# A change to a kernel

A Trainium2 kernel in raw Bass. Each change is traced through the code before it is run; then its result is given, and at the end why.

## The inputs

From the reference program:

~~~python
D_MODEL = 1024
BATCH = 1
SEQ = 256
DEPTH = 2
CTX_LEN = 256
GRID_W = 64
D_MIX = D_MODEL
DIFF_HEADS = 4
DIFF_HEAD_DIM = 32
DIFF_V_DIM = 2 * DIFF_HEAD_DIM
DIFF_WIDTH = DIFF_HEADS * DIFF_V_DIM
HGRN_HEADS = 4
HGRN_K = 128
HGRN_V = 128
HGRN_WIDTH = HGRN_HEADS * HGRN_V
HGRN_CHUNK = 32
SWA_Q_HEADS = 4
SWA_KV_HEADS = 2
SWA_GROUP = SWA_Q_HEADS // SWA_KV_HEADS
SWA_HEAD_DIM = 64
SWA_WIDTH = SWA_Q_HEADS * SWA_HEAD_DIM
WINDOW = 128
Q_BLOCK = 128
D_FF = 2816
N_EXPERTS = 8
TOP_K = 2
ROPE_BASE = 10000.0
NORM_EPS = 1e-6
IN_SIZES = (DIFF_WIDTH,) * 3 + (HGRN_WIDTH,) * 5 + (SWA_WIDTH, SWA_KV_HEADS * SWA_HEAD_DIM, SWA_KV_HEADS * SWA_HEAD_DIM)
D_IN = sum(IN_SIZES)
N_DENSE = (DEPTH + 1) // 2
N_MOE = DEPTH // 2
F32 = jnp.float32
kernel_name = 'hymba_style_diffusion_hybrid_trunk'
_drawn_inputs = setup_inputs
def setup_inputs(seed: int = 0) -> dict:
    key = jax.random.key(seed)
    ks = jax.random.split(key, 24)
    nrm = lambda k, shape, s: jax.random.normal(k, shape, F32) * s
    gain = lambda k, shape: 1.0 + 0.02 * jax.random.normal(k, shape, F32)
    return {
        'x': nrm(ks[0], (BATCH, SEQ, D_MODEL), 1.0),
        'c': nrm(ks[1], (BATCH, D_MODEL), 1.0),
        'ctx': nrm(ks[2], (BATCH, CTX_LEN, D_MODEL), 1.0),
        'c_ctx': nrm(ks[3], (D_MODEL,), 1.0),
        'ada_w': nrm(ks[4], (DEPTH, D_MODEL, 6 * D_MODEL), 0.5 * D_MODEL ** -0.5),
        'ada_b': nrm(ks[5], (DEPTH, 6 * D_MODEL), 0.02),
        'norm_mix_g': gain(ks[6], (DEPTH, D_MODEL)),
        'norm_ffn_g': gain(ks[7], (DEPTH, D_MODEL)),
        'w_in': nrm(ks[8], (DEPTH, D_MODEL, D_IN), D_MODEL ** -0.5),
        'w_out': nrm(ks[9], (DEPTH, D_MIX, D_MODEL), D_MIX ** -0.5),
        'diff_qk_norm_g': gain(ks[10], (DEPTH, 2, DIFF_HEAD_DIM)),
        'diff_lambda': nrm(ks[11], (DEPTH, 4, DIFF_HEAD_DIM), 0.1),
        'diff_subln_g': gain(ks[12], (DEPTH, DIFF_V_DIM)),
        'hgrn_lb_logits': nrm(ks[13], (2, DEPTH, HGRN_WIDTH), 0.5),
        'hgrn_norm_g': gain(ks[14], (DEPTH, HGRN_V)),
        'swa_qk_norm_g': gain(ks[15], (DEPTH, 2, SWA_HEAD_DIM)),
        'swa_sink': nrm(ks[16], (DEPTH, SWA_Q_HEADS), 0.5),
        'ffn_w1': nrm(ks[17], (N_DENSE, D_MODEL, D_FF), D_MODEL ** -0.5),
        'ffn_w3': nrm(ks[18], (N_DENSE, D_MODEL, D_FF), D_MODEL ** -0.5),
        'ffn_w2': nrm(ks[19], (N_DENSE, D_FF, D_MODEL), D_FF ** -0.5),
        'moe_router': nrm(ks[20], (N_MOE, D_MODEL, N_EXPERTS), D_MODEL ** -0.5),
        'moe_w1': nrm(ks[21], (N_MOE, N_EXPERTS, D_MODEL, D_FF), D_MODEL ** -0.5),
        'moe_w3': nrm(ks[22], (N_MOE, N_EXPERTS, D_MODEL, D_FF), D_MODEL ** -0.5),
        'moe_w2': nrm(ks[23], (N_MOE, N_EXPERTS, D_FF, D_MODEL), D_FF ** -0.5),
    }
def setup_inputs(seed=0):
    import zlib
    import numpy as np
    out = dict(_drawn_inputs(seed))
    spreads = {}
    factors = {'norm_mix_g': 6.389,
     'norm_ffn_g': 3.872,
     'diff_qk_norm_g': 8.0,
     'diff_lambda': 2.712,
     'diff_subln_g': 50.52,
     'hgrn_lb_logits': 8.0,
     'hgrn_norm_g': 6.904,
     'swa_qk_norm_g': 8.0,
     'swa_sink': 8.0}
    for name, (base, spread) in spreads.items():
        noise = np.random.default_rng([zlib.crc32(name.encode()), seed]).standard_normal(out[name].shape)
        drawn = base * np.exp(spread * noise) if base else spread * noise
        out[name] = jnp.asarray(drawn.astype(out[name].dtype))
    for name, factor in factors.items():
        out[name] = (out[name] * factor).astype(out[name].dtype)
    return out
~~~

## The kernel

This version passes the check below. Parts that the changes do not touch are left out, as marked.

~~~python
from contextlib import ExitStack
import math
import numpy as np
import concourse.bass as bass
import concourse.mybir as mybir
F32 = mybir.dt.float32
U8 = mybir.dt.uint8
BF16 = mybir.dt.bfloat16
I32 = mybir.dt.int32
ALU = mybir.AluOpType
ACT = mybir.ActivationFunctionType
AX = mybir.AxisListType
P = 128
D = 1024
KC = D // P
NT = 4
CTX_TILES, LAT_TILES = (0, 1), (2, 3)
DEPTH = 2
D_IN = 3840
D_FF = 2816
FC = D_FF // P
N_EXP = 8
EPS = 1e-6
GRID_W = 64
WINDOW = 128
NH = 4
C_AQK, C_AV, C_BQ, C_BI, C_BFF, C_BFB, C_BG, C_C = 0, 512, 768, 1280, 1792, 2304, 2816, 3328
LEVELS = [1, 2, 4, 8, 16, 32, 64]
FT = [(0, 512), (512, 512), (1024, 512), (1536, 512), (2048, 512), (2560, 256)]
K_ID, K_TRI, K_ONE, K_IOTA, K_C32, K_S32, K_C64, K_S64, K_SWA, K_REV, K_SELT, K_E12, K_SEL8 = range(13)
K_WIDTH = {K_ID: 128, K_TRI: 128, K_ONE: 128, K_IOTA: 128, K_C32: 64, K_S32: 64, K_C64: 128,
           K_S64: 128, K_SWA: 256, K_REV: 16, K_SELT: 256, K_E12: 24, K_SEL8: 8}
K_AT = {k: sum(K_WIDTH[j] for j in range(k)) for k in K_WIDTH}
K_ALL = sum(K_WIDTH.values())
def constants():
    k = np.zeros((P, K_ALL), np.float32)
    def put(name, a):
        a = np.asarray(a, np.float32)
        k[:a.shape[0], K_AT[name]:K_AT[name] + a.shape[1]] = a
# ... lines 40 to 62 left out
    put(K_REV, np.broadcast_to(np.tile(8.0 - np.arange(8), 2), (P, 16)))
# ... lines 64 to 77 left out
def bc(ap, axis, n):
    ap = ap.unsqueeze(axis)
    shape = list(ap.shape)
    shape[axis] = n
    return ap.to_broadcast(shape)
def trunk(nc, t):
    ctx = ExitStack()
    with ctx:
        def sb(name, shape, dt=F32):
            return ctx.enter_context(nc.sbuf_tensor(name, shape, dt))
        sems = {}
        def S(name):
            if name not in sems:
                sems[name] = ctx.enter_context(nc.semaphore(name))
            return sems[name]
        X = sb("X", [P, NT, D])
        GATE = sb("GATE", [P, 2, 2, D])
        K = sb("K", [P, K_ALL])
        BYTES = sb("BYTES", [P, 1792], U8)
        M8 = BYTES[:, 0:len(LEVELS) * P].rearrange("p (n t) -> p n t", t=P)
        ARENA = sb("ARENA", [P, 161 * 256])
        MT = sb("MT", [P, DEPTH, 6, KC, 2])
        SC = sb("SC", [P, KC, 32])
        VECS = sb("VECS", [P, 48])
        GMIX = VECS[:, 0:16].rearrange("p (l k) -> p l k", l=DEPTH)
        GFFN = VECS[:, 16:32].rearrange("p (l k) -> p l k", l=DEPTH)
        LBL = VECS[:, 32:48].rearrange("p (d l h) -> p d l h", d=2, l=DEPTH)
        QKG = sb("QKG", [P, DEPTH, 2, 32])
        SUBG = sb("SUBG", [P, DEPTH, 64])
        HNG = sb("HNG", [P, DEPTH, 128])
        SQKG = sb("SQKG", [P, DEPTH, 2, 64])
        SINK = sb("SINK", [P, DEPTH, NH])
        NSINK = sb("NSINK", [P, DEPTH, NH])
        LBT = sb("LBT", [P, 6, 2, NH])
        LAM = sb("LAM", [P, DEPTH, 6])
        ROUT = sb("ROUT", [P, KC, N_EXP])
        NEGH = sb("NEGH", [P, 64])
        STAT = sb("STAT", [P, 3, 96])
        PS = ctx.enter_context(nc.psum_tensor("PS", [P, 8, 512], F32))
        def B(i):
            return PS[:, i, :]
        def kc(name, w=None):
            return K[:, K_AT[name]:K_AT[name] + (w or K_WIDTH[name])]
        ident = kc(K_ID)
        def A(at, *shape):
            n = int(np.prod(shape))
            a = int(at * 256)
            v = ARENA[:, a:a + n]
            names = "abcde"[:len(shape)]
            if len(shape) == 1:
                return v
            return v.rearrange(f"p ({' '.join(names)}) -> p {' '.join(names)}", **dict(zip(names[1:], shape[1:])))
        ST = A(100, NH, 512)
        Q = A(16, NH, 512)
        QP = [A(32, NH, 512), A(24, NH, 512)]
        KE = [A(40, NH, 512), A(48, NH, 512)]
        FG = [A(56, NH, 512), A(64, NH, 512)]
        TB = [A(108, 1024), A(112, 1024)]
        KEX = A(116, NH, 512)
        SST = A(56, 3, 2, NH, P)
        KDT = A(68, 2, NH, P)
        V = A(72, NT, 512)
        G = A(80, NT, 512)
        AQK = A(88, NT, 512)
        AV = A(96, NT, 256)
        CQKV = A(100, NT, 512)
        MIXAC = A(88, NT, 512)
        MIXB = A(16, NT, 512)
        XN = A(24, NT, D)
        HT = A(0, KC, 512)
        TMP = A(108, NT, 512)
        TMP2 = A(116, NT, 512)
        QKT = A(108, 4, 512)
        CT = A(116, 3, 512)
        AST = A(122, 6, 32, 2)
        EX = A(24, 4, 2, 512)
        AT = A(124, 2, 512)
        SQ = A(124, NT, 256)
        SQJ = A(40, NT, 512)
        SQX = [A(0, NT, D), A(93, NT, D), A(93, NT, D), A(20, NT, D)]
        LAMV = A(68, DEPTH, 4, 32)
        ROWS = A(57, P)
        MASKF = A(60, len(LEVELS) * P)
        YT = A(24, 2, 512)
        ADAB = [A(124, 512), A(101, 512)]
        MROW = [A(126, 512), A(103, 512)]
        def parts(at, kib, *shape):
            v = ARENA[:, 256 * at:256 * (at + kib)].bitcast(BF16).rearrange(
                "p (h a b) -> p h a b", h=2, b=shape[-1])
            return v[:, 0], v[:, 1]
        ACTH, ACTL = parts(16, 44, FC, 512)
        HTH, HTL = parts(113, 16, KC, 512)
        MTH, MTL = parts(0, 16, KC, 512)
        WSPLIT = [parts(61 + 16 * i, 16, KC, 512) for i in range(2)]
        HSPLIT = [parts(145 + 8 * i, 8, KC // 2, 512) for i in range(2)]
        UT = A(93, 4, 512)
        FTMP = A(61, 8, 512)
        in_layer0 = {
            "proj_mm": 8 * NT, "proj_act": 5 * NT, "proj_dve": 3 * NT,
            "qk_sq": 2, "qk_ss": 2, "qk_ms": 2, "qk_rstd": 2, "qk_x": 1 + NT, "qk_gained": 4, "qk_turned": 12,
            "qk_rotated": 4,
            "s_kt": 6, "s_kd": 6, "s_kv": 6, "s_st": 6 * NH, "s_o": NT, "s_sq": NT * NH, "t_tp": 7,
            "t_act": 4, "t_dve": 3, "dp_x": NT, "o_gated": 2 * NT,
            "o_added": 2 * NT, "out_mm": 2 * NT}
        for p in range(2):
            in_layer0.update({f"h{p}_mm": 1 + len(LEVELS), f"h{p}_taken": 1 + len(LEVELS), f"h{p}_keys": 2 * len(LEVELS)})
            for d in range(2):
                in_layer0.update({f"h{d}{p}_qp": 1, f"h{d}{p}_upd": 3 * len(LEVELS)})
        for step in ("s", "mx", "nb", "exp", "r", "ratio", "p", "pt", "at", "pv", "o"):
            in_layer0["a_" + step] = 2 * NH * NT
        def since(L, name):
            return L * in_layer0[name]
        RAW_AT = {"R0": A(129, KC, 512), "R1": A(145, KC, 512), "E0": A(40, KC, 512), "E1": A(72, KC, 512),
                  "E2": A(24, KC, 512),
                  "H0": A(129, KC // 2, 512), "H1": A(137, KC // 2, 512)}
        BLOCKS = {"R0": (0, 1), "R1": (2, 3), "E0": (4,), "E1": (5,), "E2": (6,), "H0": (0,), "H1": (1,)}
        free = {6: ("norm_tp", KC)}
        loads = {place: 0 for place in RAW_AT}
        slot_users = {"W": [], "H": []}
        items = {}
        def rows_of(v):
            return v.rearrange("p k n -> p (k n)").rearrange("p (c n) -> p c n", n=D)
        def item(key, place, pieces, used, split=False, part=lambda v: v):
            loads[place] += 16 * len(pieces)
            it = dict(place=place, full=loads[place], raw=part(RAW_AT[place]),
                      place_free=sorted({free[b] for b in BLOCKS[place] if b in free}),
                      loads=[(ada_view(RAW_AT[place]) if where == "ada" else
                              RAW_AT[place][:, :, where] if where else rows_of(part(RAW_AT[place])), src)
                             for where, src in pieces])
            items[key] = it
            for b in BLOCKS[place]:
# ... lines 209 to 221 left out
        def cols(w, a, n):
            return w.rearrange("(k p) n -> p k n", p=P)[:, :, a:a + n]
        def proj_units(L):
            out = []
            lat = LAT_TILES if L == DEPTH - 1 else range(NT)
            for key, kind, c0, w, eng in (
                    ("aqk", "N", C_AQK, 512, "dve"), ("c", "N", C_C, 512, "dve"),
                    ("bff", "T", C_BFF, 512, "act"), ("bfb", "T", C_BFB, 512, "act"),
                    ("bq", "T", C_BQ, 512, "act"), ("av", "N", C_AV, 256, "dve"),
                    ("bi", "N", C_BI, 512, "act"), ("bg", "N", C_BG, 512, "act")):
                for u in (lat if key == "bg" else range(4)):
                    out.append((key, u, kind, c0, w, eng))
            return out
        def ada_view(v):
            return v.rearrange("p k n -> p (k n)").rearrange("p (k n) -> p k n", n=2048)
        def ada_item(L, j, place):
            i, kk = divmod(j, 4)
            src = t["ada_w"][L].rearrange("(k p) n -> p k n", p=P)[:, 2 * kk:2 * kk + 2, 2048 * i:2048 * i + 2048]
            item(("ada", L, j), place, [("ada", src)], ("ada_mm", 12 * L + j + 1))
        SPLIT_ITEMS = [(w, n) for n in range(len(FT)) for w in ("w1", "w3")] + [("w2", n) for n in range(6)]
        ADA_CHUNKS = {40 * (j + 1) // 12: j for j in range(12)}
        FFN_LOADS = [(4 * (m - 2) + 1, 0, key) for m, key in enumerate(SPLIT_ITEMS)]
        FFN_LOADS += [(0 if j == 0 else 40 * j // 12, 1, ("ada", 1, j)) for j in range(12)]
        FFN_LOADS = [key for _, _, key in sorted(FFN_LOADS, key=lambda load: load[:2])]
        for L in range(DEPTH):
# ... lines 247 to 286 left out
        def raw_full(eng, key):
            it = items[key]
            eng.wait_ge(S(f"ring_full_{it['place']}"), it["full"])
            return it["raw"]
        def act_split(act, key):
            it, raw = items[key], raw_full(act, key)
            if it["slot_free"]:
                act.wait_ge(S(it["slot_free"][0]), it["slot_free"][1])
            act.activation(it["hi"], raw, ACT.Copy).then_inc(S("split_hi"), 1)
        def dve_split(dve, key):
            it = items[key]
            dve.wait_ge(S("split_hi"), it["number"])
            dve.tensor_tensor(it["lo"], it["raw"], it["hi"], ALU.subtract).then_inc(S("split_lo"), 1)
        def pe_parts(pe, key):
            it = items[key]
            pe.wait_ge(S("split_lo"), it["number"])
            return it["hi"], it["lo"]
        def gate(L, which, r):
            return GATE[:, which, r, :] if L == 0 else GATE[:, 0, 1 - which, :]
        ENG = ("pe", "act", "dve", "pool")
        stage_count = {e: 0 for e in ENG}
        def stage_end(eng, me):
            eng.drain().then_inc(S(f"{me}_stage_done"), 1)
            stage_count[me] += 1
            for other in ENG:
                if other != me:
                    eng.wait_ge(S(f"{other}_stage_done"), stage_count[me])
        def rng(L):
            return (0, 1) if L < DEPTH - 1 else (1,)
        def tiles(L):
            return range(NT) if L < DEPTH - 1 else LAT_TILES
        block = ctx.enter_context(nc.Block())
        ADA_ACC = 7
        def ada_steps(L, i):
            turned = [("turned", 0, 0)]
            if i == 0:
                return turned
            return turned + [("gate", 2 * (i - 1) + half, r) for half in range(2) for r in rng(L)]
        def ada_bank(L, i):
            return 7 if (L, i) in ((0, 1), (0, 2)) else 6
        ada_first, count = {}, 0
        for L in range(DEPTH):
# ... lines 329 to 331 left out
        def ada_end(L, i):
            return ada_first[L, i] + len(ada_steps(L, i))
# ... lines 334 to 353 left out
        def act_ada_row(act, L, i):
            act.wait_ge(S("ada_mm"), 12 * L + 4 * i + 4)
            if 3 * L + i >= 1:
                act.wait_ge(S("ada_spread"), ada_first[L, i])
            act.activation(MROW[L], B(ADA_ACC), ACT.Copy).then_inc(S("ada_row"), 1)
        def pe_ada_spread(pe, L, i, step):
            kind, g, r = ada_steps(L, i)[step]
# ... lines 361 to 373 left out
        def dve_ada_cp(dve, L, i, step):
            kind, g, r = ada_steps(L, i)[step]
            b = ada_bank(L, i)
            dve.wait_ge(S("ada_spread"), ada_first[L, i] + step + 1)
            if kind == "gate":
                half = g % 2
                dve.tensor_copy(gate(L, i - 1, r)[:, 512 * half:512 * half + 512], B(b)).then_inc(S("ada_cp"), 1)
                return
            src = B(b)[:, 0:32].rearrange("p (c m h r) -> p m h c r", c=4, m=2, h=2)
            for m in {0: (0, 1), 1: (3,), 2: (4,)}[i]:
                ins = dve.tensor_copy(MT[:, L, m, :, :].rearrange("p (h c) r -> p h c r", h=2), src[:, m % 2])
            ins.then_inc(S("ada_cp"), 1)
        def dve_ada_gain(dve, L, m):
            g = {1: GMIX, 4: GFFN}[m]
            dve.wait_ge(S("ada_cp"), ada_first[L, 0 if m == 1 else 2] + 1)
            dve.scalar_tensor_tensor(out=MT[:, L, m, :, :], in0=MT[:, L, m, :, :], scalar=1.0, in1=bc(g[:, L, :], 2, 2),
                                     op0=ALU.add, op1=ALU.mult).then_inc(S("ada_gained"), 1)
        def norm_tiles(L, which):
            return list(range(NT)) if which == 0 else list(tiles(L))
        def act_squares(act, v):
            L, which = divmod(v, 2)
            tt = norm_tiles(L, which)
            for j, x in enumerate(tt):
                if v == 0 and x % 2 == 0:
                    act.wait_ge(S("ctx_loaded" if x == 0 else "x_loaded"), 16)
                if v == 2:
                    act.wait_ge(S("ffn_added"), 2 * x + 2)
                if which == 1:
                    act.wait_ge(S("o_added"), since(L, "o_added") + len(tt) + j + 1)
                act.activation(SQX[v][:, x, :], X[:, x, :], ACT.Square,
                               accum_out=STAT[:, 0, x:x + 1]).then_inc(S("norm_ss"), 1)
        def turn_bank(v, k):
            return (0, 1, 2, 3, 5, 0, 1, 2)[k] if v == 0 else k % 4
# ... lines 407 to 423 left out
        def pool_norm(pool, v):
            n, (L, which) = "norm_", divmod(v, 2)
            tt = norm_tiles(L, which)
            a, b = tt[0], tt[-1] + 1
            pool.wait_ge(S(n + "ss"), 4 * v + len(tt))
            if v == 0:
                pool.wait_ge(S("filled"), 2)
            pool.tensor_scalar(STAT[:, 1, a:b], STAT[:, 0, a:b], 1.0 / D, EPS, ALU.mult, ALU.add).then_inc(S(n + "ms"), 1)
            pool.wait_ge(S(n + "ms"), v + 1)
            pool.tensor_tensor(STAT[:, 2, a:b], STAT[:, 1, a:b], NEGH[:, 0:b - a], ALU.pow).then_inc(S(n + "rstd"), 1)
# ... lines 434 to 467 left out
        FIRST = 6 * NT
        FILL_BANKS = (7, 6)
        def proj_places(L):
            seen = {"act": 0, "dve": 0}
            for n, (key, u, kind, c0, w, eng) in enumerate(proj_units(L)):
                i = seen[eng]
                seen[eng] += 1
                bank = FILL_BANKS[(n - FIRST) % 2] if n >= FIRST else i % 4 if eng == "act" else 4 + i % 3
                yield key, u, kind, w, eng, bank, i
        ADA_IN_PROJ = {}
        for j in range(4, 12):
            ADA_IN_PROJ.setdefault((2, 3, 4, 5, 8, 9, 10, 11)[j - 4], []).append(("mm", j))
        for i, at in ((1, (6, 6, 6, 7, 7)), (2, (16, 16, 17, 17, 18))):
            for step in range(5):
                ADA_IN_PROJ.setdefault(at[step], []).append(("spread", i, step))
        def proj_part(L, key, u, w):
            late = L == DEPTH - 1 and (key == "bq" or key in ("aqk", "c") and u in CTX_TILES)
            return slice(256, 512) if late else slice(0, 512 if key in ("bff", "bfb", "bq") else w)
        def pe_proj_mm(pe, L, n, k):
            key, u, kind, w, eng, bank, i = list(proj_places(L))[n]
            slot, part = items[key, L]["raw"], proj_part(L, key, u, w)
            if kind == "T":
                mm = pe.matmul(B(bank)[:, part], slot[:, k, P * u:P * u + P], HT[:, k, part], start=k == 0, stop=k == KC - 1)
            else:
                mm = pe.matmul(B(bank)[:, part], HT[:, k, P * u:P * u + P], slot[:, k, part], start=k == 0, stop=k == KC - 1)
            if k == KC - 1:
                mm.then_inc(S("proj_mm"), 1)
# ... lines 495 to 508 left out
        def gate_units(L):
            return len(proj_units(L)) - FIRST - NT
        def pe_proj_fill(pe, L, step):
            j, k = divmod(step, KC)
            if k == 0:
                key, u, kind, w, eng, bank, i = list(proj_places(L))[FIRST + j]
                if key == "bi" and u == 0 or key == "bg" and u == proj_units(L)[-1][1] - (NT if L == 0 else 2) + 1:
                    raw_full(pe, (key, L))
                if j == 1:
                    pe.wait_ge(S("t_act"), since(L, "t_act") + 4)
                if j >= 2:
                    pe.wait_ge(S("proj_act"), since(L, "proj_act") + i - 1)
            pe_proj_mm(pe, L, FIRST + j, k)
        def act_proj_one(act, L, n):
            key, u, kind, w, eng, bank, i = list(proj_places(L))[n]
            act.wait_ge(S("proj_mm"), since(L, "proj_mm") + n + 1)
            if key == "bq":
                part = proj_part(L, key, u, w)
                act.activation(Q[:, u, part], B(bank)[:, part], ACT.Silu).then_inc(S("proj_act"), 1)
            elif key in ("bi", "bg"):
                act.activation((V if key == "bi" else G)[:, u, :], B(bank),
                               ACT.Copy if key == "bi" else ACT.Silu).then_inc(S("proj_act"), 1)
            else:
                d = 0 if key == "bff" else 1
                act.activation(FG[d][:, u, :], B(bank), ACT.Sigmoid)
                act.activation(KE[d][:, u, :], B(bank), ACT.Sigmoid, scale=-1.0).then_inc(S("proj_act"), 1)
        def act_proj_first(act, L):
            if L == 0:
                act_ada_row(act, 0, 1)
            for n in range(2 * NT, 5 * NT):
                if L == 0 and n == 3 * NT:
                    act_ada_row(act, 0, 2)
                act_proj_one(act, L, n)
        def dve_proj_one(dve, L, n):
            key, u, kind, w, eng, bank, i = list(proj_places(L))[n]
            part = proj_part(L, key, u, w)
            dve.wait_ge(S("proj_mm"), since(L, "proj_mm") + n + 1)
            dve.tensor_copy({"aqk": AQK, "c": CQKV, "av": AV}[key][:, u, part], B(bank)[:, part]).then_inc(S("proj_dve"), 1)
        def dve_proj_first(dve, L):
            for n in range(2 * NT):
# ... lines 549 to 589 left out
        def pool_qk(pool, L):
# ... lines 591 to 598 left out
            for x in LAT_TILES:
                for src, dim, g, kcos, ksin in ((AQK[:, x, :], 32, 16, K_C32, K_S32),
# ... lines 601 to 615 left out
                    pool.wait_ge(S(n + "turned"), since(L, n + "turned") + k)
                    pool.tensor_tensor(src, TMP[:, x, 0:w], TMP2[:, x, 0:w], ALU.add).then_inc(S(n + "rotated"), 1)
                    pool.wait_ge(S(n + "rotated"), since(L, n + "rotated") + k // 3)
        PAIRS = [slice(0, 2), slice(2, 4)]
        def first_query(L):
            return 256 if L == DEPTH - 1 else 0
        def dve_gates(dve, L):
            dve.wait_ge(S("proj_act"), since(L, "proj_act") + 2 * NH)
            for d in range(2):
                for h in range(NH):
                    dve.tensor_scalar(FG[d][:, h, :], FG[d][:, h, :], LBT[:, 5, d, h:h + 1], LBT[:, 4, d, h:h + 1],
                                      ALU.mult, ALU.add)
                    dve.tensor_scalar(KE[d][:, h, :], KE[d][:, h, :], LBT[:, 5, d, h:h + 1], None, ALU.mult)
        def hgrn_queries(eng, L, d, p):
            a = first_query(L)
            eng.tensor_tensor(QP[d][:, PAIRS[p], a:], Q[:, PAIRS[p], a:], FG[d][:, PAIRS[p], a:],
                              ALU.mult).then_inc(S(f"h{d}{p}_qp"), 1)
        def hgrn_double(eng, L, d, p, n_level):
            n, m, a = f"h{d}{p}_", LEVELS[n_level], first_query(L)
            def totals(level):
                flat = FG[d].rearrange("p a b -> p (a b)") if level % 2 == 0 else TB[d]
                w = NH * 512 // LEVELS[level] if level < len(LEVELS) else NH * NT
                return flat[:, w // 2 * p:w // 2 * (p + 1)]
            tv = totals(n_level).rearrange("p (g b h) -> p g b h", g=2, h=2)
            early, late = (0, 1) if d == 0 else (1, 0)
            qv = QP[d][:, PAIRS[p], a:].rearrange("p g (b h m) -> p g b h m", h=2, m=m)[:, :, :, late, :]
            kv = KE[d][:, PAIRS[p], :].rearrange("p g (b h m) -> p g b h m", h=2, m=m)[:, :, :, early, :]
            eng.wait_ge(S(f"h{p}_mm"), since(L, f"h{p}_mm") + n_level + 2)
            eng.wait_ge(S(n + "qp"), since(L, n + "qp") + 1)
            if n_level:
                eng.wait_ge(S(n + "upd"), since(L, n + "upd") + 3 * n_level)
            for g in range(2):
                qt = tv[:, g, a // (2 * m):, early]
                ins = eng.tensor_tensor(qv[:, g], qv[:, g], bc(qt, 2, m), ALU.mult)
            ins.then_inc(S(n + "upd"), 1)
            for g in range(2):
                ins = eng.tensor_tensor(kv[:, g], kv[:, g], bc(tv[:, g, :, late], 2, m), ALU.mult)
            ins.then_inc(S(n + "upd"), 1)
            new = totals(n_level + 1).rearrange("p (g b) -> p g b", g=2)
            eng.tensor_tensor(new, tv[:, :, :, 0], tv[:, :, :, 1], ALU.mult).then_inc(S(n + "upd"), 1)
        SIDE = NH * 512
        def crossed_queries(h, x, m):
            a = 256 * 24 + 512 * h + P * x
            v = ARENA[:, a:a + 2 * (SIDE + m)].rearrange("p (g w) -> p g w", g=2)[:, :, 0:P]
            return v.rearrange("p g (b two m) -> p b g two m", two=2, m=m)[:, :, :, 0, :]
        def act_cross_keys(act, L, n_level, p):
            a, m = first_query(L), LEVELS[n_level]
            if n_level:
                act.wait_ge(S(f"h{p}_mm"), since(L, f"h{p}_mm") + n_level + 1)
            for d in range(2):
                if n_level:
                    act.wait_ge(S(f"h{d}{p}_upd"), since(L, f"h{d}{p}_upd") + 3 * n_level)
                def halves(v):
                    return v[:, PAIRS[p], a:].rearrange("p g (b h m) -> p g b h m", h=2, m=m)[:, :, :, d, :]
                act.activation(halves(KEX), halves(KE[d]), ACT.Copy).then_inc(S(f"h{p}_keys"), 1)
        def level_bank(n_level, p):
            return 2 * ((2 * (n_level + 1) + p) % 3)
        def pe_levels(pe, L):
            ts = list(tiles(L))
            for n_level in range(-1, len(LEVELS)):
                for p in range(2):
                    if n_level >= 0:
                        for d in range(2):
                            n = f"h{d}{p}_"
                            if n_level == 0:
                                pe.wait_ge(S(n + "qp"), since(L, n + "qp") + 1)
                            else:
                                pe.wait_ge(S(n + "upd"), since(L, n + "upd") + 3 * n_level)
                        pe.wait_ge(S(f"h{p}_keys"), since(L, f"h{p}_keys") + 2 * n_level + 2)
                    at = 2 * (n_level + 1) + p
                    if at >= 3:
                        pe.wait_ge(S(f"h{1 - p}_taken"), since(L, f"h{1 - p}_taken") + (at - 3) // 2 + 1)
                    for h in range(2 * p, 2 * p + 2):
                        bank = B(level_bank(n_level, p) + h % 2)
                        for x in ts:
                            c = slice(P * x, P * x + P)
                            if n_level < 0:
                                pe.matmul(bank[:, c], KE[0][:, h, c], Q[:, h, c], start=True, stop=False)
                                mm = pe.matmul(bank[:, c], KE[1][:, h, c], Q[:, h, c], start=False, stop=True)
                                continue
                            mm = pe.matmul(bank[:, c], KEX[:, h, c], crossed_queries(h, x, LEVELS[n_level]), start=True, stop=True)
                    mm.then_inc(S(f"h{p}_mm"), 1)
                    w = KC * gate_units(L)
                    for step in range(w * at // 16, w * (at + 1) // 16):
                        pe_proj_fill(pe, L, KC * NT + step)
        def act_levels(act, L):
            taken = 0
            for n_level in range(len(LEVELS)):
                for p in range(2):
                    act_cross_keys(act, L, n_level, p)
                    done = KC * gate_units(L) * (2 * n_level + p + 1) // 16 // KC
                    while taken < done:
                        act_proj_one(act, L, FIRST + NT + taken)
                        taken += 1
            for j in range(taken, gate_units(L)):
                act_proj_one(act, L, FIRST + NT + j)
        def dve_take(dve, L, p, n_level):
            ts = list(tiles(L))
            a, nt = P * ts[0], len(ts)
            bank = level_bank(n_level, p)
            dve.wait_ge(S(f"h{p}_mm"), since(L, f"h{p}_mm") + n_level + 2)
            src = PS[:, bank:bank + 2, a:].rearrange("p g (x t) -> p g x t", t=P)
            dst = ST[:, PAIRS[p], a:].rearrange("p g (x t) -> p g x t", t=P)
            if n_level < 0:
                ins = dve.tensor_tensor(dst, src, bc(bc(ident, 1, nt), 1, 2), ALU.mult)
            else:
                dve.wait_ge(S(f"h{p}_taken"), since(L, f"h{p}_taken") + n_level + 1)
                ins = dve.copy_predicated(dst, bc(bc(M8[:, n_level, :], 1, nt), 1, 2), src)
            ins.then_inc(S(f"h{p}_taken"), 1)
        DVE_SIDES, POOL_SIDES = (0, 1), ()
        def dve_levels(dve, L):
            for p in range(2):
                for d in DVE_SIDES:
                    hgrn_queries(dve, L, d, p)
            for p in range(2):
                dve_take(dve, L, p, -1)
            for n_level in range(len(LEVELS)):
                for p in range(2):
                    for d in DVE_SIDES:
                        hgrn_double(dve, L, d, p, n_level)
                for p in range(2):
                    dve_take(dve, L, p, n_level)
        def pool_levels(pool, L):
            for p in range(2):
                for d in POOL_SIDES:
                    hgrn_queries(pool, L, d, p)
            for n_level in range(len(LEVELS)):
                for p in range(2):
                    for d in POOL_SIDES:
                        hgrn_double(pool, L, d, p, n_level)
        def pe_mix(pe, L):
            pe_norm(pe, L, 0)
            pe_proj_first(pe, L)
            pe_qkt(pe, L)
            pe_att(pe, L)
        def act_mix(act, L):
            act_norm(act, L, 0)
            act_proj_first(act, L)
            act_qkt(act, L)
            act_att(act, L)
        def dve_mix(dve, L):
            dve_norm(dve, L, 0)
            dve_proj_first(dve, L)
            dve_qkt(dve, L)
            dve_att(dve, L)
        ORDER = [(0, 1, 2, 3), (1, 0, 3, 2)]
        def pe_states(pe, L):
# ... lines 763 to 779 left out
            pe.wait_ge(S(n + "st"), since(L, n + "st") + 6 * NH)
            for j, x in enumerate(tiles(L)):
                c = slice(P * x, P * x + P)
                for h in range(NH):
                    o = B(j)[:, P * h:P * h + P]
                    v = V[:, x, P * h:P * h + P]
                    pairs = [(ST[:, h, c], v)]
                    for d in range(2):
                        i = ORDER[d].index(x)
# ... lines 789 to 793 left out
        def act_states(act, L):
            n = "s_"
            rows, nt = out_rows(L)
            for i in range(3):
                for d in range(2):
# ... lines 799 to 801 left out
                    act.activation(KDT[:, d, :, :], B(4 * (i % 2) + d).rearrange("p (h k) -> p h k", k=P),
                                   ACT.Copy).then_inc(S(n + "kd"), 1)
            for j in range(nt):
                act.wait_ge(S(n + "o"), since(L, n + "o") + j + 1)
# ... lines 806 to 833 left out
        def pool_states(pool, L):
            nt = out_rows(L)[1]
            for n, dim, a, ready in (("dp_", 64, 0, L + 1), ("s_", 128, 48, since(L, "s_sq") + NH * nt)):
                pool.wait_ge(S("dp_ss" if n == "dp_" else "s_sq"), ready)
                b = a + NH * nt
                pool.tensor_scalar(STAT[:, 1, a:b], STAT[:, 0, a:b], 1.0 / dim, EPS, ALU.mult, ALU.add).then_inc(S(n + "ms"), 1)
                pool.wait_ge(S(n + "ms"), L + 1)
                pool.tensor_tensor(STAT[:, 2, a:b], STAT[:, 1, a:b], NEGH[:, 0:b - a], ALU.pow).then_inc(S(n + "rstd"), 1)
        def out_rows(L):
            ts = list(tiles(L))
            return slice(ts[0], ts[-1] + 1), len(ts)
# ... lines 845 to 867 left out
        def units(L):
            return [(kind, h, x) for x in tiles(L) for h in range(NH) for kind in "DW"]
        def keys(x):
            return 256 if x in CTX_TILES else 512
        def pe_qkt(pe, L):
            n = "t_"
            pe.wait_ge(S("qk_rotated"), since(L, "qk_rotated") + 4)
            pe.wait_ge(S("proj_act"), since(L, "proj_act") + 3 * NT)
            pe.wait_ge(S("proj_dve"), since(L, "proj_dve") + 3 * NT)
            if L == 0:
                pe.wait_ge(S("ada_cp"), ada_end(0, 2))
            for b in range(7):
                for x in range(NT):
                    src = AQK[:, x, P * b:P * b + P] if b < 4 else CQKV[:, x, P * (b - 4):P * (b - 3)]
                    mm = pe.transpose(B(b)[:, P * x:P * x + P], src, ident)
                mm.then_inc(S(n + "tp"), 1)
        def act_qkt(act, L):
            for b in range(0, 7, 2):
                act.wait_ge(S("t_tp"), since(L, "t_tp") + b + 1)
                act.activation(QKT[:, b, :] if b < 4 else CT[:, b - 4, :], B(b), ACT.Copy).then_inc(S("t_act"), 1)
        def dve_qkt(dve, L):
            for b in range(1, 7, 2):
                dve.wait_ge(S("t_tp"), since(L, "t_tp") + b + 1)
                dve.tensor_copy(QKT[:, b, :] if b < 4 else CT[:, b - 4, :], B(b)).then_inc(S("t_dve"), 1)
        def fill_range(L, s):
            total, steps = KC * (NT - 1), len(units(L)) + 3
            return range(KC + total * s // steps, KC + total * (s + 1) // steps)
        def pe_att(pe, L):
# ... lines 896 to 900 left out
            for s in range(len(us) + 3):
# ... lines 902 to 923 left out
                if 2 <= s < len(us) + 2:
                    u = s - 2
                    pe.wait_ge(S(n + "p"), since(L, n + "p") + u + 1)
                    if u >= 1:
                        pe.wait_ge(S(n + "at"), since(L, n + "at") + u)
                    for k in range(keys(us[u][2]) // P):
                        mm = pe.transpose(B(4)[:, P * k:P * k + P], EX[:, u % 4, 0, P * k:P * k + P], ident)
                    mm.then_inc(S(n + "pt"), 1)
                if s >= 3:
                    u = s - 3
                    kind, h, x = us[u]
                    pe.wait_ge(S(n + "at"), since(L, n + "at") + u + 1)
                    if u >= 1:
                        pe.wait_ge(S(n + "o"), since(L, n + "o") + u)
# ... lines 938 to 942 left out
        def act_att(act, L):
            n, us = "a_", units(L)
            act_proj_one(act, L, FIRST)
            for s in range(len(us) + 3):
                if s < len(us):
# ... lines 948 to 957 left out
                    else:
                        act.activation(AST[:, 3, s, 0:1], SINK[:, L, h:h + 1], ACT.Exp, bias=AST[:, 1, s, 0:1])
                        ins = act.activation(EX[:, s % 4, 0, 0:nk], B(2 * (s % 2))[:, 0:nk], ACT.Exp, bias=AST[:, 1, s, 0:1],
                                             scale=64 ** -0.5, accum_out=AST[:, 2, s, 0:1])
                    ins.then_inc(S(n + "exp"), 1)
                for step in fill_range(L, s - 1) if s else ():
                    if step % KC == KC - 1:
                        act_proj_one(act, L, FIRST + step // KC)
                if 2 <= s < len(us) + 2:
# ... lines 967 to 969 left out
                    if u >= 2:
                        act.wait_ge(S(n + "pv"), since(L, n + "pv") + u - 1)
                    act.activation(AT[:, u % 2, 0:nk], B(4)[:, 0:nk], ACT.Copy).then_inc(S(n + "at"), 1)
            act_proj_one(act, L, FIRST + NT - 1)
        def dve_att(dve, L):
# ... lines 975 to 1018 left out
        def mix_block(x, k):
            if k in (2, 3, 4, 5):
                return MIXB[:, x, P * (k - 2):P * (k - 1)]
            c = P * k if k < 2 else P * (k - 4)
            return MIXAC[:, x, c:c + P]
# ... lines 1024 to 1045 left out
        def act_out(act, L):
            n, a = "o_", P * tiles(L)[0]
            for half in range(2):
                act_split(act, ("out", L, 0, half))
            for k in range(KC):
                act.wait_ge(S(n + "tp"), KC * L + k + 1)
                act.activation(MTH[:, k, a:], B(k % 4)[:, a:], ACT.Copy).then_inc(S(n + "mt_hi"), 1)
            for half in range(2):
                act_split(act, ("out", L, 1, half))
            act_squares(act, 2 * L + 1)
# ... lines 1056 to 1076 left out
        def ffn_chunks(key):
            m = SPLIT_ITEMS.index(key)
            return range(4 * m, 4 * m + FT[key[1]][1] // P)
# ... lines 1080 to 1090 left out
                    def y_block(c, x):
                        for n, (a, w) in enumerate(((ACTH, hi), (ACTH, lo), (ACTL, hi))):
                            for h in range(2):
                                at = D * (c - 4 * key[1]) + 512 * h
                                mm = pe.matmul(B(2 * x + h), a[:, c, P * x:P * x + P], w[:, at:at + 512],
                                               start=c == 0 and n == 0, stop=c == FC - 1 and n == 2)
                        return mm
# ... lines 1098 to 1137 left out
        def act_ffn(act):
            for k in range(KC):
                act.wait_ge(S("norm_ht_act" if k % 2 else "norm_ht_dve"), 8 + 2 * (k // 2 + 1))
                act.activation(HTH[:, k, :], HT[:, k, :], ACT.Copy).then_inc(S("in_hi"), 1)
            for key in SPLIT_ITEMS:
                if key != SPLIT_ITEMS[-1]:
# ... lines 1144 to 1146 left out
                for c, chunk in enumerate(ffn_chunks(key)):
# ... lines 1148 to 1155 left out
                    else:
                        act.wait_ge(S("ffn_act"), i + 1)
                        act.activation(ACTH[:, i, :], UT[:, i % 4, :], ACT.Copy).then_inc(S("ffn_hi"), 1)
            act_squares(act, 2)
        def dve_ffn(dve):
# ... lines 1161 to 1204 left out
        SLOTS = 96
        NPIECE, NSLOT = 24, 8
        HALF, HB = D_FF // 2, FC // 2
        RAW = [A(at, 3 * D) for at in (40, 52, 64, 76, 96, 108, 0, 12)]
        EARLY = 6
        WHI = [v.bitcast(BF16).rearrange("p (n two) -> p n two", two=2)[:, :, 1] for v in RAW]
        WLO = [A(at, 3 * D // 2).bitcast(BF16) for at in (24, 30, 88, 120, 126, 132, 138, 144)]
        UA = [A(150, HB * SLOTS), A(154.125, HB * SLOTS)]
        AEH = [v.bitcast(BF16).rearrange("p (n two) -> p n two", two=2)[:, :, 1] for v in UA]
        AEL = [A(158.25, HB * SLOTS // 2).bitcast(BF16), A(36, HB * SLOTS // 2).bitcast(BF16)]
        HEH, HEL = [A(at, KC * SLOTS // 2).bitcast(BF16).rearrange("p (k s) -> p k s", k=KC) for at in (38.0625, 94)]
        PG = [A(39.5625, SLOTS), A(95.5, SLOTS)]
        MOLD = BYTES
        PT = MOLD[:, 0:1024].bitcast(F32).rearrange("p (x s) -> p x s", x=2)
        PH = MOLD[:, 1024:1408].bitcast(BF16).rearrange("p (x s) -> p x s", x=2)
        XLP = GATE[:, 1, :, :].rearrange("p a n -> p (a n)").bitcast(BF16).rearrange("p (h x n) -> p h x n", h=2, x=2)
        XLH, XLL = XLP[:, 0], XLP[:, 1]
        YE = GATE[:, 0, 1, :]
        Y = X[:, 0:2, :]
        RT = A(16, 9, 2, N_EXP)
        RV = A(17, 8, 2)
        NROUNDS = 3
        NIT = NROUNDS * N_EXP + 1
        POS = sb("POS", [P, 2, NIT])
        GT = MOLD[:, 1408:1408 + 8 * NIT].bitcast(F32).rearrange("p (x n) -> p x n", x=2)
        CNT = MOLD[:, 1776:1792].bitcast(F32)
        NROUND = sb("NROUND", [P, 1], I32)
# ... lines 1232 to 1249 left out
        def dve_route(dve):
            step = [0]
            def then(ins):
                step[0] += 1
                ins.then_inc(S("r_step"), 1)
                dve.wait_ge(S("r_step"), step[0])
            dve.wait_ge(S("r_logits"), 1)
# ... lines 1257 to 1295 left out
        def act_route(act):
            act.wait_ge(S("r_sel"), 1)
            act.activation(RV[:, 5, :], RV[:, 4, :], ACT.Exp).then_inc(S("r_exp"), 1)
            act.wait_ge(S("r_rows"), 1)
            for j in range(4):
                act.activation(XLH[:, j // 2, 512 * (j % 2):512 * (j % 2) + 512], B(4 + j),
                               ACT.Copy).then_inc(S("r_high"), 1)
        UBANK, VBANK, YBANK, GBANK, TBANK = 0, 3, 6, 0, 2
        GROUPS = [(0, 4), (4, 8), (8, HB)]
        YBLOCKS = [(3 * j, 3 * j + 3) for j in range(6)] + [(18, 20), (20, 22)]
        USED, FULL = 20, 12
        def uv_bank(bank0, b):
            return B(bank0 + b // 4)[:, SLOTS * (b % 4):SLOTS * (b % 4) + SLOTS]
        def rounds(eng, body):
            n = eng.value_load(NROUND[0:1, 0:1], min_val=1, max_val=NROUNDS)
            with eng.Fori(0, n) as c:
                with eng.Fori(0, N_EXP) as e:
                    body(c * N_EXP + e, e)
        def piece_words(q):
            return 2 * HALF if q < 16 else D * (YBLOCKS[q - 16][1] - YBLOCKS[q - 16][0])
        def sp_slot_free(sp, i, q):
            if q < 8:
                sp.wait_ge(S("m_used"), USED * i + 13 + q)
            elif q % 4 == 3:
                sp.wait_ge(S("m_full"), FULL * i + 3 * (q // 4 - 1))
            else:
                sp.wait_ge(S("m_used"), USED * i + USED + 3 * (q // 4 - 2) + q % 4 + 1)
        def sp_piece(sp, i, e, q):
# ... lines 1324 to 1332 left out
            else:
# ... lines 1334 to 1336 left out
                dst = RAW[q % NSLOT][:, 0:D * (c1 - c0)].rearrange("p (c n) -> p c n", n=D)
            sp.dma_start(dst, src).then_inc(S(f"m_raw{q % NSLOT}"), 16)
        def sp_moe(sp):
            for other in ENG:
# ... lines 1341 to 1355 left out
        def pe_gather(pe, i):
            pe.wait_ge(S("m_onehot"), 2 * i + 2)
            for k in range(KC):
                for n, (part, x) in enumerate(((XLH, 0), (XLH, 1), (XLL, 0), (XLL, 1))):
                    mm = pe.matmul(B(GBANK + k // 4)[:, SLOTS * (k % 4):SLOTS * (k % 4) + SLOTS],
                                   part[:, x, P * k:P * k + P], PH[:, x, :], start=n == 0, stop=n == 3)
                if k % 4 == 3:
                    mm.then_inc(S("m_gathered"), 1)
        def pe_scatter(pe, x):
            for h in range(2):
                pe.matmul(B(YBANK + h), PT[0:SLOTS, x, :], YE[0:SLOTS, 512 * h:512 * h + 512], start=True,
                          stop=True).then_inc(S("m_scattered"), 1)
        def pe_moe_first(pe):
            pe.sem_inc(S("m_used"), NSLOT - EARLY)
            flat = PT.rearrange("p x s -> p (x s)")
            for h in range(2):
                for a in (0, 256):
                    pe.matmul(B(YBANK + h)[0:SLOTS, a:a + 256], PT[:, 0, 0:SLOTS], flat, start=True, stop=True)
            pe_gather(pe, 0)
# ... lines 1375 to 1440 left out
        def act_tokens(act, i):
            for h in range(2):
                act.wait_ge(S("m_gathered"), 2 * i + h + 1)
                act.activation(HEH[:, 4 * h:4 * h + 4, :], B(GBANK + h)[:, 0:4 * SLOTS].rearrange("p (k s) -> p k s", s=SLOTS),
                               ACT.Copy).then_inc(S("m_he_hi"), 1)
        def dve_tokens(dve, i):
            for h in range(2):
                dve.wait_ge(S("m_he_hi"), 2 * i + h + 1)
                dve.tensor_tensor(HEL[:, 4 * h:4 * h + 4, :], B(GBANK + h)[:, 0:4 * SLOTS].rearrange("p (k s) -> p k s", s=SLOTS),
                                  HEH[:, 4 * h:4 * h + 4, :], ALU.subtract).then_inc(S("m_he_lo"), 1)
        def dve_onehot(dve, i):
            for x in range(2):
                dve.tensor_scalar(PH[:, x, :], kc(K_IOTA, SLOTS), POS[:, x, bass.ds(i, 1)], None,
                                  ALU.is_equal).then_inc(S("m_onehot"), 1)
        def act_output(act):
            for h in range(2):
                act.activation(YE[0:SLOTS, 512 * h:512 * h + 512], B(YBANK + h)[0:SLOTS, :], ACT.Copy).then_inc(S("m_ye"), 1)
        def act_silu_u(act, i, half):
            for n, (b0, b1) in enumerate(GROUPS):
                act.wait_ge(S("m_full"), FULL * i + 6 * half + n + 1)
                act.activation(UA[half][:, SLOTS * b0:SLOTS * b1], B(UBANK + n)[:, 0:SLOTS * (b1 - b0)],
                               ACT.Silu).then_inc(S("m_u"), 1)
        def dve_add(dve, x, count):
            for h in range(2):
                dve.wait_ge(S("m_scattered"), count + h + 1)
                v = Y[:, x, 512 * h:512 * h + 512]
                dve.tensor_tensor(v, B(YBANK + h), v, ALU.add).then_inc(S("m_added"), 1)
        def dve_hidden(dve, i, half):
            for n, (b0, b1) in enumerate(GROUPS):
                dve.wait_ge(S("m_full"), FULL * i + 6 * half + 3 + n + 1)
                dve.wait_ge(S("m_u"), 6 * i + 3 * half + n + 1)
                v = UA[half][:, SLOTS * b0:SLOTS * b1]
                dve.tensor_tensor(v, B(VBANK + n)[:, 0:SLOTS * (b1 - b0)], v, ALU.mult).then_inc(S("m_hidden"), 1)
            dve.wait_ge(S("m_hidden"), 6 * i + 3 * half + 3)
            dve.tensor_tensor(AEL[half], UA[half], AEH[half], ALU.subtract).then_inc(S("m_ae_lo"), 1)
        def act_moe(act):
            def body(i, e):
                act.wait_ge(S("m_used"), USED * i + USED)
                act_output(act)
                act_silu_u(act, i, 0)
                act_silu_u(act, i, 1)
                act_tokens(act, i + 1)
            rounds(act, body)
            act.drain()
            n = act.value_load(NROUND[0:1, 0:1], min_val=1, max_val=NROUNDS)
            act.wait_ge(S("m_used"), n * (USED * N_EXP) + USED)
            act_output(act)
# ... lines 1488 to 1513 left out
        def pe_moe_last(pe):
            for x in range(2):
                for h in range(2):
                    pe.matmul(B(4 + 2 * x + h), PT[0:SLOTS, x, :], YE[0:SLOTS, 512 * h:512 * h + 512], start=True, stop=True)
        def dve_moe_last(dve):
            for j in range(4):
                v = Y[:, j // 2, 512 * (j % 2):512 * (j % 2) + 512]
                dve.tensor_tensor(v, B(4 + j), v, ALU.add).then_inc(S("y_added"), 1)
            dve.wait_ge(S("y_added"), 4)
        def dve_last(dve):
            dve.tensor_tensor(Y, Y, gate(1, 1, 1).unsqueeze(1).to_broadcast([P, 2, D]), ALU.mult).then_inc(S("y_gated"), 1)
            dve.wait_ge(S("y_gated"), 1)
            dve.tensor_tensor(X[:, 2:4, :], X[:, 2:4, :], Y, ALU.add).then_inc(S("x_done"), 1)
        SMALL = [(MASKF, t["masks"]),
# ... lines 1528 to 1534 left out
        ROW_LOADS = [(0, 8, t["c_ctx"].rearrange("(k p) -> k p", p=P)),
# ... lines 1536 to 1539 left out
        ROWS_BANK = 5
        def pe_rows(pe):
            pe.wait_ge(S("rows_loaded"), 16 * len(ROW_LOADS))
            pe.transpose(B(ROWS_BANK)[:, 0:64], ROWS[0:64, :], ident[0:64, 0:64]).then_inc(S("rows_turned"), 1)
        def dve_setup(dve):
            step = [0]
            def then(ins):
                step[0] += 1
                ins.then_inc(S("setup_step"), 1)
                dve.wait_ge(S("setup_step"), step[0])
            dve.wait_ge(S("rows_turned"), 1)
# ... lines 1551 to 1578 left out
        def dve_fill(dve):
            dve.memset(SC[:, :, :], 0.0).then_inc(S("filled"), 1)
            dve.memset(NEGH[:, :], -0.5).then_inc(S("filled"), 1)
        def act_load(act):
            for dst, src in SMALL:
                act.dma_start(dst, src, allow_slow_non_contiguous=True).then_inc(S("small_loaded"), 16)
        def act_silu_c(act):
            act.wait_ge(S("filled"), 1)
            act.wait_ge(S("vecs_copied"), 1)
            act.activation(SC[:, :, 0:2], B(ROWS_BANK)[:, 0:16].rearrange("p (r k) -> p k r", r=2),
                           ACT.Silu).then_inc(S("sc_ready"), 1)
        def act_setup(act):
            act.wait_ge(S("lb_ready"), 1)
            act.wait_ge(S("lam_ready"), 1)
            act.activation(LAM[:, :, 2:4], LAM[:, :, 0:2], ACT.Exp)
            act.activation(LBT[:, 1:3, :, :], LBT[:, 1:3, :, :], ACT.Exp).then_inc(S("setup_exp"), 1)
        FFN_STAGE = 4
        EARLY_STAGE = 8
        @block.sync
        def _(sp):
            for r0, r1, src in ROW_LOADS:
                sp.dma_start(ROWS[r0:r1, :], src).then_inc(S("rows_loaded"), 16)
            sp.dma_start(K[:, :], t["consts"]).then_inc(S("consts_loaded"), 16)
            sp.dma_start(X[:, 0:2, :], t["ctx"][0].rearrange("(a p) n -> p a n", p=P)).then_inc(S("ctx_loaded"), 16)
            sp.dma_start(X[:, 2:4, :], t["x"][0].rearrange("(a p) n -> p a n", p=P)).then_inc(S("x_loaded"), 16)
            for key, it in items.items():
                if key[0] == "ada" and key[2] == 0:
                    L = key[1]
# ... lines 1607 to 1613 left out
                for dst, src in it["loads"]:
                    sp.dma_start(dst, src).then_inc(S(f"ring_full_{it['place']}"), 16)
            sp_moe(sp)
            sp.wait_ge(S("x_done"), 1)
# ... lines 1618 to 1708 left out
_INS = ['x', 'c', 'ctx', 'c_ctx', 'ada_w', 'ada_b', 'norm_mix_g', 'norm_ffn_g', 'w_in', 'w_out',
        'diff_qk_norm_g', 'diff_lambda', 'diff_subln_g', 'hgrn_lb_logits', 'hgrn_norm_g',
        'swa_qk_norm_g', 'swa_sink', 'ffn_w1', 'ffn_w3', 'ffn_w2', 'moe_router', 'moe_w1', 'moe_w3', 'moe_w2']
def kernel(**inputs):
# ... lines 1713 to 1717 left out
    for name, a in [(n, inputs[n]) for n in _INS] + [("consts", k), ("masks", masks)]:
        a = np.ascontiguousarray(a)
        arrays["in_" + name] = a
        t[name] = nc.dram_tensor("in_" + name, a.shape, mybir.dt.from_np(a.dtype), kind="ExternalInput").ap()
    t["out"] = nc.dram_tensor("out_x", (1, 256, D), F32, kind="ExternalOutput").ap()
# ... lines 1723 to 1726 left out
~~~

## The check

Each version is built for the chip and then run in the instruction-level simulator with its race detector on. The run must end, and the outputs must be finite and agree with the reference within bounds. A version can fail by a data race, a semaphore race, a deadlock, NaN or inf, wrong values, a read of memory that it has not written, or a refusal by the build. The simulator fills memory that was never written with NaN and refuses most reads of bytes that still belong to an earlier tile. The race detector takes semaphore waits and drains, with what follows from them, as order. Queue order serves between TensorE's matmuls and transposes, except in the row-tile case below; on another engine it does not order a compute instruction's write after an earlier compute instruction's read, whatever the distance. It also counts as data races, when nothing orders them, two engines on one PSUM bank and 32-partition quadrant, reads included; two matmuls from different row tiles of one tiling mode into one bank and quadrant; and two Pool instructions in which different Q7 cores both read or both write the same 16 partitions, the cores being counted from each operand's start partition. A wait on an engine's compute instruction covers its earlier compute instructions. Most reads of SBUF or PSUM bytes last written under another tensor's name are refused, padding included.

## Change 1, to the kernel above

~~~diff
--- before.py
+++ after.py
@@ -180,7 +180,7 @@
             "t_act": 4, "t_dve": 3, "dp_x": NT, "o_gated": 2 * NT,
             "o_added": 2 * NT, "out_mm": 2 * NT}
         for p in range(2):
-            in_layer0.update({f"h{p}_mm": 1 + len(LEVELS), f"h{p}_taken": 1 + len(LEVELS), f"h{p}_keys": 2 * len(LEVELS)})
+            in_layer0.update({f"h{p}_mm": 1 + len(LEVELS), f"h{p}_taken": 1 + 5, f"h{p}_rect": len(LEVELS) - 5, f"h{p}_keys": 2 * len(LEVELS)})
             for d in range(2):
                 in_layer0.update({f"h{d}{p}_qp": 1, f"h{d}{p}_upd": 3 * len(LEVELS)})
         for step in ("s", "mx", "nb", "exp", "r", "ratio", "p", "pt", "at", "pv", "o"):
@@ -684,7 +684,11 @@
                         pe.wait_ge(S(f"h{p}_keys"), since(L, f"h{p}_keys") + 2 * n_level + 2)
                     at = 2 * (n_level + 1) + p
                     if at >= 3:
-                        pe.wait_ge(S(f"h{1 - p}_taken"), since(L, f"h{1 - p}_taken") + (at - 3) // 2 + 1)
+                        before = (at - 3) // 2 - 1
+                        if before < RECT:
+                            pe.wait_ge(S(f"h{1 - p}_taken"), since(L, f"h{1 - p}_taken") + before + 2)
+                        else:
+                            pe.wait_ge(S(f"h{1 - p}_rect"), since(L, f"h{1 - p}_rect") + before - RECT + 1)
                     for h in range(2 * p, 2 * p + 2):
                         bank = B(level_bank(n_level, p) + h % 2)
                         for x in ts:
@@ -702,11 +706,15 @@
             taken = 0
             for n_level in range(len(LEVELS)):
                 for p in range(2):
+                    if n_level > RECT:
+                        act_take(act, L, p, n_level - 1)
                     act_cross_keys(act, L, n_level, p)
                     done = KC * gate_units(L) * (2 * n_level + p + 1) // 16 // KC
                     while taken < done:
                         act_proj_one(act, L, FIRST + NT + taken)
                         taken += 1
+            for p in range(2):
+                act_take(act, L, p, len(LEVELS) - 1)
             for j in range(taken, gate_units(L)):
                 act_proj_one(act, L, FIRST + NT + j)
         def dve_take(dve, L, p, n_level):
@@ -722,6 +730,19 @@
                 dve.wait_ge(S(f"h{p}_taken"), since(L, f"h{p}_taken") + n_level + 1)
                 ins = dve.copy_predicated(dst, bc(bc(M8[:, n_level, :], 1, nt), 1, 2), src)
             ins.then_inc(S(f"h{p}_taken"), 1)
+        RECT = 5
+        def act_take(act, L, p, n_level):
+            ts, m = list(tiles(L)), LEVELS[n_level]
+            a = P * ts[0]
+            bank = level_bank(n_level, p)
+            act.wait_ge(S(f"h{p}_mm"), since(L, f"h{p}_mm") + n_level + 2)
+            act.wait_ge(S(f"h{p}_taken"), since(L, f"h{p}_taken") + 1 + RECT)
+            for b in range(P // m):
+                s, t0 = slice(m * b, m * b + m), m * (b ^ 1)
+                src = PS[s, bank:bank + 2, a:].rearrange("p g (x t) -> p g x t", t=P)[:, :, :, t0:t0 + m]
+                dst = ST[s, PAIRS[p], a:].rearrange("p g (x t) -> p g x t", t=P)[:, :, :, t0:t0 + m]
+                ins = act.activation(dst, src, ACT.Copy)
+            ins.then_inc(S(f"h{p}_rect"), 1)
         DVE_SIDES, POOL_SIDES = (0, 1), ()
         def dve_levels(dve, L):
             for p in range(2):
@@ -734,7 +755,8 @@
                     for d in DVE_SIDES:
                         hgrn_double(dve, L, d, p, n_level)
                 for p in range(2):
-                    dve_take(dve, L, p, n_level)
+                    if n_level < RECT:
+                        dve_take(dve, L, p, n_level)
         def pool_levels(pool, L):
             for p in range(2):
                 for d in POOL_SIDES:
~~~

### Trace

1. The diff, hunk by hunk.
- `in_layer0`: `h{p}_taken` goes from 8 to 6 per layer; the new semaphores `h{p}_rect` get 2 per layer.
- `pe_levels`: the bank-reuse wait for `at >= 3` goes to `h{1-p}_taken` or `h{1-p}_rect`, depending on `before`.
- `act_levels`: `act_take(act, L, p, n_level - 1)` comes before the level-6 keys, and two level-6 takes come after the loop, before the leftover `act_proj_one` calls.
- `act_take` and `RECT = 5`: ScalarE copies rectangles of `PS[s, bank:bank+2]` into `ST[s, PAIRS[p]]` for m = 32 and 64.
- `dve_levels`: `dve_take` runs only for `n_level < RECT`.

2. Names. `RECT` and `act_take` are assigned below their users in `trunk`, but the users are closures that are called only once the block code runs. `since(L, "h0_rect")` finds its key in the updated dictionary. That closes.

3. Counts. `dve_take` runs for -1 and 0..4, six increments per p and layer, matching `1 + 5`. Its own wait, `since + n_level + 1`, asks for 1 at level 0 and 5 at level 4, and for 7 and 11 in layer 1. `act_take` runs once for level 5 (at `n_level` 6, since 6 > 5) and once for level 6, so 2 = `len(LEVELS) - 5`. The increment sits on the last activation of each take only.

4. Does PE's new wait name the right consumer? The bank is `2 * (at % 3)`, so step `at` must wait for the take of `at - 3`.
- at=3 (level 0, p=1): `before` = -1, `h0_taken` >= 1, the diagonal take.
- at=4: `before` = -1, `h1_taken` >= 1.
- at=12 (level 5, p=0): `before` = 3, `h1_taken` >= 5, level 3.
- at=13: `before` = 4, `h0_taken` >= 6.
- at=14: `before` = 4, `h1_taken` >= 6.
- at=15 (level 6, p=1): `before` = 5, `h0_rect` >= 1, the level-5 take of p=0, at=12, banks 0 and 1.
Each is the previous user of the same bank pair, so no matmul overwrites an unread bank in the loop.

5. Do PE and ACT wait for each other? At `n_level` 6, ACT runs `act_take(0,5)`, needing `h0_mm` >= 7 (at=12) and `h0_taken` >= 6 (the level-4 take). PE's at=12 needs only level-5 keys, updates and level-3 takes. ACT then gives the keys (6,0), runs `act_take(1,5)` on at=13, and gives the keys (6,1). PE's at=14 needs the keys (6,0), 18 updates per d and `h1_taken` >= 6. The 18 updates come from level-5 doublings, which DVE does after its level-4 takes. PE's at=15 needs `h0_rect` >= 1, already done by ACT before the keys (6,0). No cycle there.

6. The takes after the loop delay the leftover `act_proj_one`. Could PE, in a fill before at=15's matmuls, need that leftover? In layer 0 `gate_units` is 32 - 24 - 4 = 4, w = 32, two fill steps per `at`. `k == 0` falls at at = 0, 4, 8 and 12 only. At at=12, j = 7 and i = 19, so the wait is `proj_act` >= 18, which covers the first two bg units. ACT's `done` is 1 after (1,1), 2 after (3,1), 3 after (5,1), so both exist. In layer 1 there are two units, w = 16, with `k == 0` at at = 0 and 8. No fill at 14 or 15 waits, hence `act_take(1,6)` gets `h1_mm` >= 8.

7. Do the rectangles equal what the mask chose? In `crossed_queries`, g=0 starts at `A(24)`, QP[1], and gives the early half-blocks; g=1 starts SIDE + m words on, QP[0] shifted by m, the late ones. `KEX` takes early keys from `KE[0]` and late keys from `KE[1]`. Output partition s is a key and column t a query. Useful products are early s with late t and late s with early t inside a 2m block: key block b, query block `b ^ 1`. For m=32 the pairs are 0:32 to 32, 32:64 to 0, 64:96 to 96, 96:128 to 64; for m=64, 0:64 to 64 and 64:128 to 0. The mask builder is left out, but this is the only set for which the matmul gives meaningful values. The transposed choice would be the same set, since the relation is symmetric.

8. Do earlier levels own those `ST` bytes? The diagonal take writes everything, zero off the diagonal, then smaller levels write their blocks. `act_take` waits for `h{p}_taken` >= `since + 6`, so DVE's writes to that pair are ordered before ACT's. Levels 5 and 6 write disjoint rectangles. In layer 1, `a` = 256 gives two x tiles on both sides.

9. Operand legality. Partitions start at 0, 32, 64 or 96 and come from dim 0; free dims are g, x, t, three of them. ScalarE may read fp32 PSUM, as the Trainium skill's PSUM page states; each destination is fp32 SBUF. `ACT.Copy` keeps the values.

10. PSUM conflicts. ACT reads banks 0/1 (at=12), 2/3 (at=13), 4/5 (at=14), 0/1 (at=15). Meanwhile PE may write 4/5 during the reads of 0/1 and 2/3; its at=15 write of 0/1 is held by `h0_rect`. The read of 4/5 for (0,6) may overlap PE's write of 0/1. Fills use 7 and 6. DVE reads no level-5 or level-6 PSUM bank any more; its doublings touch SBUF only.

11. Did the removed DVE takes order anything else? DVE's level-6 doublings rewrite QP and KE after `h{p}_mm` >= 8, which covers PE's reads and, through the `keys` wait, ACT's reads of KE. `hgrn_double` waits by `upd` itself.

12. Who reads `ST` next? `pe_states` uses it as an operand after `s_st` >= `since + 6 * NH`. DVE's program order formerly could serve; now ACT's writes need cover. ACT's `KDT` copies increment `s_kd` and belong to `act_states`. If that follows `act_levels`, a wait on `s_kd` covers the takes. Lines 763 to 779, 799 to 801 and the block bodies are left out, as is whether a `stage_end`, which drains every engine, parts levels from states. Were a hidden wait still to ask for eight `h{p}_taken`, it would stall; no printed line does so.

13. The space of semaphores grows by two; the Trainium skill gives 256 per core, and the total cannot be formed from printed lines.

14. Weighing. No printed line yields a fault. The riskiest access is PE's at=15 write into banks 0/1 while ACT may still read level 5, and the `h0_rect` wait closes it. Next is the `ST` read in `pe_states`, which rests on left-out ordering. The forecast is a pass, with the remaining doubt on a hidden wait or hand-over after the levels.

Verdict before the run: it passes the check (chance of passing: 83 in 100).

### Result

The version passed the check. It also gave the right result on a Trainium2 chip.

## Why change 1 passed

A near version failed with a data race:

~~~text
RaceCondition: Single-core race (core 0)
WRITE(ARENA) without proper synchronization with prior op WRITE(ARENA) which is DVE instruction #390, but this WRITE is only synchronized with DVE instructions through #389.
Prior Instruction I-17622 : DVE CopyPredicated wait:S[h0_taken]>=5 out=[dt.float32@ARENA_set+25600:[[41216, 128], [1, 1024]]] in=[dt.uint8@BYTES_set+512:[[1792, 128], [0, 2], [0, 4], [1, 128]], dt.float32@PS_set+1024:[[4096, 128], [1, 1024]]]  update:S[h0_taken]++1
[cut]
~~~

From that version to this one:

~~~diff
--- before.py
+++ after.py
@@ -737,5 +737,5 @@
             bank = level_bank(n_level, p)
             act.wait_ge(S(f"h{p}_mm"), since(L, f"h{p}_mm") + n_level + 2)
-            act.wait_ge(S(f"h{p}_taken"), since(L, f"h{p}_taken") + 1)
+            act.wait_ge(S(f"h{p}_taken"), since(L, f"h{p}_taken") + 1 + RECT)
             for b in range(P // m):
                 s, t0 = slice(m * b, m * b + m), m * (b ^ 1)
~~~

Moving levels 5 and 6 to ScalarE makes two engines write `ST`. The likeliest break is the hand-over: `dve_take` for level 4 has the whole pair as its output pattern, and `act_take` then writes rectangles inside it. The line that keeps this right is `act.wait_ge(S(f"h{p}_taken"), since(L, f"h{p}_taken") + 1 + RECT)`. In layer 0 it asks for 6: the diagonal take plus levels 0 to 4.

The near version asked for `since + 1`, the diagonal take alone. Its message names `CopyPredicated wait:S[h0_taken]>=5`, DVE #390, writing `ARENA_set+25600`, which is `A(100)`, `ST`. The wait of 5 is level 4, p=0. The later write is likely the level-5 `act_take(act, L, 0, 5)`. ScalarE had already waited, through `act_cross_keys`, for 15 updates of both pairs, the level-4 doublings that DVE issues just before its level-4 takes. That fits "only synchronized with DVE instructions through #389". `h0_mm` >= 7 does not help: of the takes, PE's level-5, p=0 step waits only for `h1_taken` >= 5, level 3.

That two engines' accesses need a semaphore between them comes from the Trainium skill's overview; the pair comes from the message. The passing version ran correctly on a chip; no chip run of the near version is shown.

The trace in hindsight. The forecast was right. Step 8 decided it: `h{p}_taken` >= `since + 6` orders DVE's writes of the pair before ScalarE's.

Step 10 is false in "PE may write 4/5 during the reads of 0/1 and 2/3", as to the level-5 read of 0/1. PE's at=14 waits for the keys (6,0), which ScalarE issues after `act_take(0,5)`, so only the read of 2/3 can overlap.

Step 14 names PE's at=15 write as riskiest, with `h0_rect` closing it. The keys (6,1), which at=15 also awaits, already follow both level-5 takes; the near run points to `ST` instead.

Steps 7, 12 and 13 leaned on left-out lines: the mask builder, the hand-over to `pe_states`, the semaphore total. The pass settles these for this build and check.

To carry over. When some steps of a chain of writes to one buffer move to another engine, check that the new writer's wait counts the last write the old engine still makes, not just its first, and that no other wait is assumed to cover it.
